# A change to a kernel

A Trainium2 kernel in Tile for eight cores. Each change is traced through the code before it is run; then its result is given, and at the end why.

## The reference

~~~python
import math
import jax, jax.numpy as jnp
from jax import lax
import numpy as np
D_MODEL = 1024
BATCH = 1
SEQ = 1024
DEPTH = 1
CHUNK = 64
Q_BLOCK = 128
HEAD_DIM = 64
DA_HEADS = 4
DA_VDIM = 2 * HEAD_DIM
DA_QK_WIDTH = DA_HEADS * 2 * HEAD_DIM
DA_WIDTH = DA_HEADS * DA_VDIM
SB_HEADS = 8
SB_WIDTH = SB_HEADS * HEAD_DIM
MIX_WIDTH = DA_WIDTH + SB_WIDTH
IN_WIDTH = 2 * DA_QK_WIDTH + DA_WIDTH + 3 * SB_WIDTH
ROPE_THETA = 500000.0
ROPE_DIM = HEAD_DIM // 4
PEER_HEADS = 8
PEER_QDIM = 256
PEER_HALF = PEER_QDIM // 2
N_KEYS = 128
N_EXPERTS = N_KEYS * N_KEYS
PEER_TOPK = 16
PEER_TOKEN_BLOCK = 128
EPS = 1e-6
kernel_name = "hybrid_diffattn_stickbreaking_peer"
def rmsnorm(x, g):
    xf = x.astype(jnp.float32)
    return xf * lax.rsqrt(jnp.mean(xf * xf, axis=-1, keepdims=True) + EPS) * g.astype(jnp.float32)
def rope_tables(seq):
    pos = jnp.arange(seq, dtype=jnp.float32)
    inv_freq = 1.0 / (ROPE_THETA ** (jnp.arange(0, ROPE_DIM, 2, dtype=jnp.float32) / ROPE_DIM))
    ang = pos[:, None] * inv_freq[None, :]
    return jnp.cos(ang), jnp.sin(ang)
def partial_rope(t, cos, sin):
    half = ROPE_DIM // 2
    t1 = t[..., :half]
    t2 = t[..., half:ROPE_DIM]
    return jnp.concatenate([t1 * cos - t2 * sin, t2 * cos + t1 * sin, t[..., ROPE_DIM:]], axis=-1)
def diff_attention(q, k, v, lam, sub_g, lambda_init):
    seq = q.shape[3]
    scale = HEAD_DIM ** -0.5
    outs = []
    for i in range(seq // Q_BLOCK):
        q0 = i * Q_BLOCK
        kend = q0 + Q_BLOCK
        s = jnp.einsum('bhcqd,bhckd->bhcqk', q[:, :, :, q0:kend], k[:, :, :, :kend]) * scale
        qpos = jnp.arange(q0, kend)
        kpos = jnp.arange(kend)
        mask = (kpos[None, :] // CHUNK) <= (qpos[:, None] // CHUNK)
        p = jax.nn.softmax(jnp.where(mask, s, -jnp.inf), axis=-1)
        w = p[:, :, 0] - lam * p[:, :, 1]
        outs.append(jnp.einsum('bhqk,bhkd->bhqd', w, v[:, :, :kend]))
    o = jnp.concatenate(outs, axis=2)
    return rmsnorm(o, sub_g) * (1.0 - lambda_init)
def stick_breaking_attention(q, k, v):
    seq = q.shape[2]
    scale = HEAD_DIM ** -0.5
    outs = []
    for i in range(seq // Q_BLOCK):
        q0 = i * Q_BLOCK
        kend = q0 + Q_BLOCK
        z = jnp.einsum('bhqd,bhkd->bhqk', q[:, :, q0:kend], k[:, :, :kend]) * scale
        qpos = jnp.arange(q0, kend)
        kpos = jnp.arange(kend)
        mask = kpos[None, :] < qpos[:, None]
        log_keep = jnp.where(mask, jax.nn.log_sigmoid(-z), 0.0)
        suffix = lax.cumsum(log_keep, axis=z.ndim - 1, reverse=True)
        log_a = jax.nn.log_sigmoid(z) + (suffix - log_keep)
        a = jnp.where(mask, jnp.exp(log_a), 0.0)
        outs.append(jnp.einsum('bhqk,bhkd->bhqd', a, v[:, :, :kend]))
    return jnp.concatenate(outs, axis=2)
def peer(xn, wq, keys, u, v):
    b, s, d = xn.shape
    t = b * s
    xt = xn.reshape(t, d)
    q = (xt @ wq.astype(jnp.float32)).reshape(t, PEER_HEADS, 2, PEER_HALF)
    sc = jnp.einsum('thcd,hcnd->thcn', q, keys.astype(jnp.float32))
    v1, i1 = lax.top_k(sc[:, :, 0], PEER_TOPK)
    v2, i2 = lax.top_k(sc[:, :, 1], PEER_TOPK)
    cand = (v1[..., :, None] + v2[..., None, :]).reshape(t, PEER_HEADS, PEER_TOPK * PEER_TOPK)
    best, ci = lax.top_k(cand, PEER_TOPK)
    e = (jnp.take_along_axis(i1, ci // PEER_TOPK, axis=-1) * N_KEYS
         + jnp.take_along_axis(i2, ci % PEER_TOPK, axis=-1))
    g = jax.nn.softmax(best, axis=-1)
    nb = t // PEER_TOKEN_BLOCK
    xb = xt.reshape(nb, PEER_TOKEN_BLOCK, d)
    eb = e.reshape(nb, PEER_TOKEN_BLOCK, PEER_HEADS * PEER_TOPK)
    gb = g.reshape(nb, PEER_TOKEN_BLOCK, PEER_HEADS * PEER_TOPK)
    def block(args):
        xx, ee, gg = args
        hid = jnp.einsum('td,tkd->tk', xx, u[ee].astype(jnp.float32))
        act = jax.nn.gelu(hid, approximate=False) * gg
        return jnp.einsum('tk,tkd->td', act, v[ee].astype(jnp.float32))
    out = lax.map(block, (xb, eb, gb))
    return out.reshape(b, s, d)
def setup_float32(seed: int = 0) -> dict:
    key = jax.random.key(0)
    ks = jax.random.split(key, 12)
    f32 = jnp.float32
    nrm = lambda k, shp, sc: jax.random.normal(k, shp, f32) * sc
    return {
        "x": nrm(ks[0], (BATCH, SEQ, D_MODEL), 1.0),
        "norm1_g": 1.0 + nrm(ks[1], (DEPTH, D_MODEL), 0.02),
        "w_in": nrm(ks[2], (DEPTH, D_MODEL, IN_WIDTH), D_MODEL ** -0.5),
        "da_qk_norm_g": 1.0 + nrm(ks[3], (DEPTH, 2, HEAD_DIM), 0.02),
        "da_lambda": nrm(ks[4], (DEPTH, 4, HEAD_DIM), 0.1),
        "da_subln_g": 1.0 + nrm(ks[5], (DEPTH, DA_VDIM), 0.02),
        "w_out": nrm(ks[6], (DEPTH, MIX_WIDTH, D_MODEL), MIX_WIDTH ** -0.5),
        "norm2_g": 1.0 + nrm(ks[7], (DEPTH, D_MODEL), 0.02),
        "peer_wq": nrm(ks[8], (DEPTH, D_MODEL, PEER_HEADS * PEER_QDIM), D_MODEL ** -0.5),
        "peer_keys": nrm(ks[9], (DEPTH, PEER_HEADS, 2, N_KEYS, PEER_HALF), PEER_HALF ** -0.5),
        "peer_u": nrm(ks[10], (DEPTH, N_EXPERTS, D_MODEL), D_MODEL ** -0.5),
        "peer_v": nrm(ks[11], (DEPTH, N_EXPERTS, D_MODEL), PEER_HEADS ** -0.5),
    }
def reference_float32(x, norm1_g, w_in, da_qk_norm_g, da_lambda, da_subln_g, w_out, norm2_g,
              peer_wq, peer_keys, peer_u, peer_v):
    b, s, _ = x.shape
    cos, sin = rope_tables(s)
    splits = [DA_QK_WIDTH, 2 * DA_QK_WIDTH, 2 * DA_QK_WIDTH + DA_WIDTH,
              2 * DA_QK_WIDTH + DA_WIDTH + SB_WIDTH, 2 * DA_QK_WIDTH + DA_WIDTH + 2 * SB_WIDTH]
    h_res = x.astype(jnp.float32)
    for l in range(DEPTH):
        lambda_init = 0.8 - 0.6 * math.exp(-0.3 * l)
        hn = rmsnorm(h_res, norm1_g[l])
        proj = hn @ w_in[l].astype(jnp.float32)
        qa, ka, va, qb, kb, vb = jnp.split(proj, splits, axis=-1)
        qa = qa.reshape(b, s, DA_HEADS, 2, HEAD_DIM).transpose(0, 2, 3, 1, 4)
        ka = ka.reshape(b, s, DA_HEADS, 2, HEAD_DIM).transpose(0, 2, 3, 1, 4)
        va = va.reshape(b, s, DA_HEADS, DA_VDIM).transpose(0, 2, 1, 3)
        qa = partial_rope(rmsnorm(qa, da_qk_norm_g[l, 0]), cos, sin)
        ka = partial_rope(rmsnorm(ka, da_qk_norm_g[l, 1]), cos, sin)
        lp = da_lambda[l].astype(jnp.float32)
        lam = jnp.exp(jnp.sum(lp[0] * lp[1])) - jnp.exp(jnp.sum(lp[2] * lp[3])) + lambda_init
        oa = diff_attention(qa, ka, va, lam, da_subln_g[l], lambda_init)
        qb = qb.reshape(b, s, SB_HEADS, HEAD_DIM).transpose(0, 2, 1, 3)
        kb = kb.reshape(b, s, SB_HEADS, HEAD_DIM).transpose(0, 2, 1, 3)
        vb = vb.reshape(b, s, SB_HEADS, HEAD_DIM).transpose(0, 2, 1, 3)
        ob = stick_breaking_attention(qb, kb, vb)
        mix = jnp.concatenate([oa.transpose(0, 2, 1, 3).reshape(b, s, DA_WIDTH),
                               ob.transpose(0, 2, 1, 3).reshape(b, s, SB_WIDTH)], axis=-1)
        h_res = h_res + mix @ w_out[l].astype(jnp.float32)
        h_res = h_res + peer(rmsnorm(h_res, norm2_g[l]), peer_wq[l], peer_keys[l], peer_u[l], peer_v[l])
    return h_res.astype(x.dtype)
_drawn_inputs = setup_float32
def setup_float32(seed=0):
    import zlib
    import numpy as np
    out = dict(_drawn_inputs(seed))
    spreads = {}
    factors = {'da_lambda': 126.824, 'da_subln_g': 2.898, 'norm2_g': 4.259}
    for name, (base, spread) in spreads.items():
        noise = np.random.default_rng([zlib.crc32(name.encode()), seed]).standard_normal(out[name].shape)
        drawn = base * np.exp(spread * noise) if base else spread * noise
        out[name] = __import__('jax').numpy.asarray(drawn.astype(out[name].dtype))
    for name, factor in factors.items():
        out[name] = (out[name] * factor).astype(out[name].dtype)
    return out
def setup_inputs():
    return {k: jnp.asarray(v).astype(jnp.bfloat16) for k, v in setup_float32(0).items()}
def reference(**inputs):
    out = reference_float32(**{k: v.astype(jnp.float32) for k, v in inputs.items()})
    return jax.tree.map(lambda v: v.astype(jnp.bfloat16), out)
~~~

## The kernel

This version passes the check below. Parts that the changes do not touch are left out, as marked.

~~~python
import math
from contextlib import ExitStack
import ml_dtypes
import numpy as np
from concourse import bass, mybir
from concourse.kernels.custom_comms.mesh import (
    tile_mesh_allgather_device,
    tile_mesh_alltoall_device,
    tile_mesh_reducescatter_device,
)
BF = mybir.dt.bfloat16
F32 = mybir.dt.float32
U32 = mybir.dt.uint32
I32 = mybir.dt.int32
AF = mybir.ActivationFunctionType
OP = mybir.AluOpType
AX = mybir.AxisListType
GROUPS = [list(range(8))]
EPS = 1e-6
NEG = -1e30
def input_shard_spec():
    ax = ("core_a", "core_b", "hbm")
    return {
        "peer_u": (None, ax, None),
        "peer_v": (None, ax, None),
    }
def _consts():
# ... lines 28 to 41 left out
    for k, v in parts.items():
        sl[k] = (cur, cur + v.shape[1])
        cur += v.shape[1]
    data = np.concatenate([v.astype(np.float32) for v in parts.values()], axis=1).astype(ml_dtypes.bfloat16)
    pos = np.arange(1024, dtype=np.float32)
    inv = (1.0 / (500000.0 ** (np.arange(0, 16, 2, dtype=np.float32) / 16))).astype(np.float32)
# ... lines 48 to 57 left out
    for j in range(8):
        dm[0, 1 + j] = np.where((tok // 128 == j) & (tok % 128 < 64), NEG, 0.0)
        dm[1, 1 + j] = np.where((tok // 128 == j) & (tok % 128 >= 64), 1.0, 0.0)
    return data, dm.astype(ml_dtypes.bfloat16), sl, cs, rows.astype(np.float32).astype(ml_dtypes.bfloat16), off
def kernel(tc, ins, outs):
    nc = tc.nc
# ... lines 64 to 73 left out
    hdram = nc.dram_tensor("hres_scratch", [128, 1024], F32)
    ncc = cdata.shape[1]
    sy, sc, ve, te, gp = nc.sync, nc.scalar, nc.vector, nc.tensor, nc.gpsimd
    pid = nc.sync.partition_id()
    with ExitStack() as st:
        pers = st.enter_context(tc.sbuf_pool(name="pers", bufs=1))
        cst = pers.tile([128, ncc], BF, name="cst")
        def C(name, lo=0, hi=None):
            a, b = csl[name]
            return cst[:, a + lo : (b if hi is None else a + hi)]
        uT = pers.tile([128, 8, 2048], BF, name="uT")
        wq = pers.tile([128, 8, 2048], BF, name="wq", tag="wqv")
        keysT = pers.tile([128, 1, 2048], BF, name="keysT")
        xn2T = pers.tile([128, 8, 128], BF, name="xn2T")
        hres = pers.tile([128, 1024], F32, name="hres")
        small = pers.tile([128, 64], F32, name="small")
        irep = pers.tile([128, 128, 16], BF, name="irep")
        epsb = pers.tile([128, 1], F32, name="epsb")
        ve.memset(epsb[:], EPS)
        sc.preload_act_table_set("natural_log_exp_and_others")
        with tc.sbuf_pool(name="att", bufs=1) as att, tc.sbuf_pool(name="att2", bufs=2) as att2, tc.psum_pool(name="psa", bufs=2) as psp:
            def ps2(dt=F32, n=1024):
                return psp.tile([128, n], dt, name="ps", tag="ps")
            def ps1(dt=F32, n=512):
                return psp.tile([128, n], dt, name="po", tag="po", bufs=4)
            def ps1b():
                return psp.tile([128, 512], F32, name="pa", tag="ps")
            def pst():
                return psp.tile([128, 512], BF, name="pt", tag="ps")
            g1 = att.tile([128, 8], BF, name="g1")
            gqk = att.tile([128, 1], BF, name="gqk")
            wS = att.tile([128, 8, 448], BF, name="wS")
            xT = pers.tile([128, 8, 1024], BF, name="xT", tag="xa")
            lpt = att.tile([128, 256], BF, name="lpt")
            subg = att.tile([128, 128], BF, name="subg")
            g2row = att.tile([128, 1024], BF, name="g2row")
            onesd = att.tile([128, 128], BF, name="onesd")
            wrm = att.tile([128, 512], BF, name="wrm")
            csT = att.tile([128, 2, 1024], F32, name="csT", tag="t_cs")
            xown = att.tile([128, 1024], BF, name="xown")
            wo = att.tile([128, 8, 1024], BF, name="wo")
            a2rs = att.tile([128, 8, 64], BF, name="a2rs")
            a2rd = att.tile([128, 8, 128], BF, name="a2rd")
            ve.memset(onesd[:], 1.0 / 1024)
            ve.memset(wrm[:], 0.0)
            qa = att.tile([128, 1024], BF, name="qa")
            ka = att.tile([128, 1024], BF, name="ka")
            gp.memset(qa[64:128, :], 0.0)
            gp.memset(ka[64:128, :], 0.0)
            gp.memset(csT[:, 0, :], 1.0)
            gp.memset(csT[:, 1, :], 0.0)
            cols = [
                (128, 64, 1536 + pid * 64),
# ... lines 127 to 135 left out
            def load_w(o, n, s):
                sy.dma_start(
                    out=wS[:, :, o : o + n],
                    in_=w_in[:, bass.ds(s, n)].rearrange("(c p) n -> p c n", p=128),
                )
# ... lines 141 to 160 left out
            sy.dma_start(out=wq[:, :, 0:1024], in_=wqv[:, :, 0:1024])
            def warm(n):
                pw = ps1()
                for k in range(n):
                    ins_ = te.matmul(pw[:], lhsT=wrm[:, 0:128], rhs=wrm[:], start=True, stop=True)
                    tc.keep_in_program_order(ins_)
            warm(30)
            g1f = att.tile([128, 8], F32, name="g1f")
            def fold(eng, lo, hi, cs):
                for c in cs:
                    if eng is sc:
                        sc.activation(wS[:, c, lo:hi], wS[:, c, lo:hi], AF.Copy, scale=g1f[:, c : c + 1])
                    else:
                        eng.tensor_scalar(out=wS[:, c, lo:hi], in0=wS[:, c, lo:hi], scalar1=g1f[:, c : c + 1], scalar2=None, op0=OP.mult)
            def chunks(lo):
                r = []
                while lo < 1024:
                    hi = min(1024, (lo // 512 + 1) * 512)
                    r.append((lo, hi))
                    lo = hi
                return r
            def mm(o, l, r, start, stop):
                te.matmul(o, lhsT=l, rhs=r, start=start, stop=stop, skip_group_check=True)
            rbc = att.tile([128, 1024], F32, name="rbc", tag="t_rbc")
            rT = att.tile([128, 8], F32, name="rT")
            qkb = att.tile([128, 2, 1024], BF, name="qkb", tag="t_x")
            gqf = att.tile([128, 1], F32, name="gqf")
            rotg = att.tile([128, 128], BF, name="rotg")
            vAB = att.tile([128, 8, 196], BF, name="vAB")
            a2ss = att.tile([128, 8, 64], BF, name="a2ss")
            a2sd = att.tile([128, 8, 128], BF, name="a2sd")
            qb2 = att.tile([128, 1024], BF, name="qb2", tag="t_racc")
            nmb = att.tile([128, 8], BF, name="nmb")
            rz = att.tile([128, 8], F32, name="rz")
            toff = [sum(1024 - 128 * bb for bb in range(b)) for b in range(8)]
            tri_n = toff[7] + 128
            def tv(t, b, lo, hi):
                return t[:, toff[b] + lo - b * 128 : toff[b] + hi - b * 128]
            spT = att.tile([128, tri_n], BF, name="spT")
            nm2 = att.tile([128, 4, 2], F32, name="nm2")
            qb, kb = qkb[:, 0, :], qkb[:, 1, :]
            gp.memset(qkb[0:64, 0, :], 0.0)
            gp.memset(qkb[0:64, 1, :], -1.0)
            gp.memset(qb2[0:64], 0.0)
            gp.memset(vAB[:, :, 192:193], 1.0)
            half = [slice(0, 512), slice(512, 1024)]
            def squares(hf, engs):
                sq = []
                for c2 in range(4):
                    q = att2.tile([128, 2, 512], BF, name=f"sq{c2 % 2}")
                    xs = xT[:, 2 * c2 : 2 * c2 + 2, half[hf]]
                    if engs[c2] is sc:
                        sc.activation(q[:], xs, AF.Square)
                    else:
                        engs[c2].tensor_mul(out=q[:], in0=xs, in1=xs)
                    sq.append(q)
                return sq
            def stats(hf, sq, ks=(0, 1)):
                pss = ps1()
                for k in ks:
                    ve.tensor_add(out=sq[2 * k][:], in0=sq[2 * k][:], in1=sq[2 * k + 1][:])
                    for c in range(2):
                        te.matmul(pss[:], lhsT=onesd[:], rhs=sq[2 * k][:, c, :], start=k == ks[0] and c == 0, stop=k == ks[1] and c == 1)
                return pss
            def stats_out(hf, pss):
                lnr = att2.tile([128, 512], F32, name="lnr")
                sc.activation(lnr[:], pss[:], AF.Ln, bias=epsb[:])
                sc.activation(rbc[:, half[hf]], lnr[:], AF.Exp, scale=-0.5)
            def project(hf, o, pa):
                for c in range(8):
                    te.matmul(pa[:, 0:512], lhsT=wS[:, c, o * 128 : o * 128 + 128], rhs=xT[:, c, half[hf]], start=c == 0, stop=c == 7)
            def scale_rows(hf, pa, *prev):
                prev = prev or None
                ts = half[hf]
                qkr = att2.tile([128, 512], F32, name="qkr")
                ve.tensor_mul(out=qkr[:], in0=pa[:, 0:512], in1=rbc[:, ts])
                qnb = att2.tile([128, 512], BF, name="qnb", tag="sqn")
                sc.copy(qnb[:], qkr[:])
                sqq = att2.tile([128, 512], BF, name="sqq", tag="sqn")
                sc.activation(sqq[:], qkr[:], AF.Square)
                t1 = att2.tile([128, 512], F32, name="t1")
                if prev is not None:
                    rope_add(prev[0], prev[1])
                    k_out(0, prev[0], prev[2])
                sc.activation(t1[:], qkr[:], AF.Copy, scale=gqf[:])
                gp.tensor_mul(out=t1[:], in0=t1[:], in1=csT[:, 0, ts])
                return qnb, sqq, t1
            def sb_rows(hf, pa):
                ts = half[hf]
                ve.scalar_tensor_tensor(out=qkb[64:128, 0, ts], in0=pa[0:64, 0:512], scalar=0.125, in1=rbc[0:64, ts], op0=OP.mult, op1=OP.mult)
                ve.tensor_mul(out=qkb[64:128, 1, ts], in0=pa[64:128, 0:512], in1=rbc[64:128, ts])
            def head_mm(qnb, sqq):
                pr, pq = ps1(), ps1()
                te.matmul(pr[:], lhsT=rotg[:], rhs=qnb[:], start=True, stop=True)
                te.matmul(pq[:], lhsT=C("bones"), rhs=sqq[:], start=True, stop=True)
                return pr, pq
            def head_rn(pq):
                rn = att2.tile([128, 512], F32, name="rn", tag="lnr")
                sc.activation(rn[:], pq[:], AF.Ln, bias=epsb[:])
                sc.activation(rn[:], rn[:], AF.Exp, scale=-0.5)
                return rn
            def rope_sin(hf, pr):
                t2 = att2.tile([128, 512], F32, name="t2", bufs=1)
                ve.tensor_mul(out=t2[:], in0=pr[:], in1=csT[:, 1, half[hf]])
                return t2
            def rope_add(t1, t2):
                ve.tensor_add(out=t1[:], in0=t1[:], in1=t2[:])
            def token_stats(sq):
                pr_ = ps1()
                for i in range(4):
                    for k in range(2):
                        for c in range(2):
                            mm(pr_[:, i : i + 1], sq[2 * k][:, c, i * 128 : i * 128 + 128], onesd[:, 0:1], k == 0 and c == 0, k == 1 and c == 1)
                return pr_
            def token_rms(hf, pr_):
                r4 = rT[:, hf * 4 : hf * 4 + 4]
                sc.activation(r4, pr_[:, 0:4], AF.Ln, bias=epsb[:])
                sc.activation(r4, r4, AF.Exp, scale=-0.5)
            def q_out(hf, t1, rn):
                ve.tensor_mul(out=qa[0:64, half[hf]], in0=t1[0:64], in1=rn[0:64])
            def k_out(hf, t1, rn):
                gp.tensor_mul(out=ka[0:64, half[hf]], in0=t1[64:128], in1=rn[64:128])
            units = [(6, 7), (4, 5), (3,), (2,), (1,), (0,)]
            def span(u):
                if u == (6, 7):
                    return ps2(), {6: -768, 7: -640}, 0
                if u == (4, 5):
                    return ps2(), {4: -512, 5: -128}, 0
                return ps2(), {u[0]: 0}, u[0] * 128
            def unit_out(t, u, p, p0):
                n = sum(1024 - b * 128 for b in u)
                return t[:, toff[u[0]] : toff[u[0]] + n], p[:, p0 : p0 + n]
            def softplus(u):
                pz, z0, p0 = span(u)
                for b in u:
                    for lo, hi in chunks(b * 128):
                        dg = lo == b * 128
                        o = z0[b]
                        mm(pz[:, lo + o : hi + o], kb[:, b * 128 : b * 128 + 128], qb[:, lo:hi], True, not dg)
                        if dg:
                            mm(pz[:, lo + o : lo + o + 128], C("ident"), C("msb"), False, True)
                dst, src = unit_out(spT, u, pz, p0)
                sc.activation(dst, src, AF.Softplus)
            def rowmax(i):
                kend = i * 128 + 128
                for hf_, (lo, hi) in enumerate(((0, min(512, kend)), (512, kend))):
                    if hi <= lo:
                        continue
                    pS = ps1()
                    mm(pS[:, 0 : hi - lo], qa[:, i * 128 : i * 128 + 128], ka[:, lo:hi], True, True)
                    dst = nmb[:, i : i + 1] if i < 4 else nm2[:, i - 4, hf_ : hf_ + 1]
                    ve.tensor_reduce(out=dst, in_=pS[:, 0 : hi - lo], axis=AX.X, op=OP.max, negate=True)
            def maxrow(hf):
                if hf:
                    ve.tensor_tensor(out=nmb[:, 4:8], in0=nm2[:, :, 0], in1=nm2[:, :, 1], op=OP.min)
                pm = ps1()
                for i in range(4):
                    mm(pm[64:65, i * 128 : i * 128 + 128], nmb[:, hf * 4 + i : hf * 4 + i + 1], C("ident"), True, True)
                ve.tensor_copy(qa[64:65, half[hf]], pm[64:65, :])
            vps = {}
            def values(b):
                if b % 2 == 0:
                    vps[b // 2] = ps1()
                o = (b % 2) * 192
                for c in range(8):
                    mm(vps[b // 2][:, o : o + 192], xT[:, c, b * 128 : b * 128 + 128], wS[:, c, 256:448], c == 0, c == 7)
            def values_out(j):
                for b in (2 * j, 2 * j + 1):
                    o = (b % 2) * 192
                    sc.activation(vAB[:, b, 0:192], vps[j][:, o : o + 192], AF.Copy, scale=rT[:, b : b + 1])
            def sb_weights(u):
                pz, z0, p0 = span(u)
                for b in reversed(u):
                    qx, qo = (qb, qb2) if b % 2 else (qb2, qb)
                    if b < 7:
                        lo, n = (b + 1) * 128, 896 - b * 128
                        fo_ = att2.tile([64, 1024], BF, name="fold", tag="qkr")
                        ve.tensor_add(out=fo_[:, 0:n], in0=tv(spT, b + 1, lo, 1024)[0:64], in1=tv(spT, b + 1, lo, 1024)[64:128])
                        ve.tensor_add(out=qx[0:64, lo:], in0=qo[0:64, lo:], in1=fo_[:, 0:n])
                    o = z0[b]
                    for lo, hi in chunks(b * 128):
                        dg = lo == b * 128
                        mm(pz[:, lo + o : hi + o], kb[:, b * 128 : b * 128 + 128], qx[:, lo:hi], True, False)
                        if dg:
                            mm(pz[:, lo + o : lo + o + 128], C("ident"), C("msb"), False, False)
                        mm(pz[:, lo + o : hi + o], C("negtri"), tv(spT, b, lo, hi), False, True)
                dst, src = unit_out(aT, u, pz, p0)
                sc.activation(dst, src, AF.Exp)
            def da_exp(u):
                pS, z0, p0 = span(u)
                for b in u:
                    o = z0[b]
                    for lo, hi in chunks(b * 128):
                        mm(pS[:, lo + o : hi + o], ka[:, b * 128 : b * 128 + 128], qa[:, lo:hi], True, True)
                dst, src = unit_out(pT, u, pS, p0)
                sc.activation(dst, src, AF.Exp, scale=0.125)
            MS = mybir.EngineType
            cx = ExitStack()
            cc = cx.enter_context(tc.collective(replica_groups=GROUPS, shared_outs=[a2rs[:], a2rd[:]], sems=2))
            with tc.manual_schedule(engines={MS.Activation, MS.DVE, MS.Pool, MS.PE}):
                ve.tensor_copy(g1f[:], g1[:])
                fold(ve, 0, 256, range(8))
                ve.tensor_copy(gqf[:], gqk[:])
                pa00, pa01 = ps1b(), ps1b()
                project(0, 0, pa00)
                sq = squares(0, (ve, sc, ve, sc))
                pss = stats(0, sq)
                pt0 = token_stats(sq)
                stats_out(0, pss)
                project(0, 1, pa01)
                pa10 = ps1()
                project(1, 0, pa10)
                token_rms(0, pt0)
                sq = squares(1, (ve, gp, ve, sc))
                ve.tensor_scalar(out=rotg[:], in0=C("rot"), scalar1=gqf[:], scalar2=None, op0=OP.mult)
                fold(gp, 256, 448, range(2))
                qnb, sqq, t10 = scale_rows(0, pa00)
                pss = stats(1, sq, (1, 0))
                pr0, pq0 = head_mm(qnb, sqq)
                fold(sc, 256, 448, range(2, 5))
                stats_out(1, pss)
                pa11 = ps1b()
# ... lines 383 to 385 left out
                t2 = rope_sin(0, pr0)
                fold(ve, 256, 448, range(5, 8))
                qnb, sqq, t11 = scale_rows(1, pa10, t10, t2, rn0)
                pt1 = token_stats(sq)
                values(0)
                q_out(0, t10, rn0)
                sb_rows(1, pa11)
                pr1, pq1 = head_mm(qnb, sqq)
                rn1 = head_rn(pq1)
                token_rms(1, pt1)
                values(1)
                t2 = rope_sin(1, pr1)
                rope_add(t11, t2)
                q_out(1, t11, rn1)
                k_out(1, t11, rn1)
                gp.tensor_copy(qb2[64:128, :], qb[64:128, :])
                softplus(units[0])
                softplus(units[1])
                values_out(0)
                values(2)
                values(3)
                values_out(1)
                rowmax(0)
                rowmax(1)
                softplus(units[2])
                rowmax(2)
                softplus(units[3])
                rowmax(3)
                values(4)
                values(5)
                values_out(2)
                softplus(units[4])
                rowmax(4)
                maxrow(0)
                softplus(units[5])
                rowmax(5)
                values(6)
                values(7)
                values_out(3)
                sc.preload_act_table_set("natural_log_exp_and_others")
                aT = att.tile([128, tri_n], BF, name="aT")
                rowmax(6)
                sb_weights(units[0])
                rowmax(7)
                sb_weights(units[1])
                maxrow(1)
                for u in units[2:]:
                    sb_weights(u)
                lpr = att.tile([128, 128], F32, name="lpr")
                lv = lpt[:].rearrange("p (a b d) -> p a b d", a=2, b=2)
                ve.tensor_mul(out=lpr[:].rearrange("p (a d) -> p a d", a=2), in0=lv[:, :, 0, :], in1=lv[:, :, 1, :])
                ls = small[:, 0:2]
                ve.reduce_sum(out=ls, in_=lpr[:].rearrange("p (a d) -> p a d", a=2), axis=AX.X)
                le = small[:, 2:4]
                sc.activation(le, ls, AF.Exp)
                neglam = small[:, 4:5]
                ve.tensor_tensor(out=neglam, in0=le[:, 1:2], in1=le[:, 0:1], op=OP.subtract)
                ve.tensor_scalar(out=neglam, in0=neglam, scalar1=-0.2, scalar2=None, op0=OP.add)
                ve.tensor_scalar(out=subg[:], in0=subg[:], scalar1=0.8, scalar2=None, op0=OP.mult)
                pT = pers.tile([128, tri_n], BF, name="pT", tag="xa")
                po = None
                def da_out(i):
                    nonlocal po
                    if i % 3 == 0:
                        po = ps1()
                    o = (i % 3) * 129
                    for b in range(i + 1):
                        mm(po[:, o : o + 129], tv(pT, b, i * 128, i * 128 + 128), vAB[:, b, 64:193], b == 0, b == i)
                    if i % 3 == 2 or i == 7:
                        i0, i1 = i - i % 3, i + 1
                        pv3 = po[:, 0:387].rearrange("p (i f) -> p i f", i=3)[:, 0 : i1 - i0, :]
                        ve.reciprocal(rz[:, i0:i1], pv3[:, :, 128])
                        ve.tensor_tensor(out=a2sd[:, i0:i1, :], in0=pv3[:, :, 0:128], in1=rz[:, i0:i1].unsqueeze(2).to_broadcast([128, i1 - i0, 128]), op=OP.mult)
                da_exp((0,))
                da_exp((1,))
                pvs = psp.tile([128, 8, 64], F32, name="pv", tag="po", bufs=4)
                for i in range(8):
                    for b in range(i + 1):
                        mm(pvs[:, i, :], tv(aT, b, i * 128, i * 128 + 128), vAB[:, b, 0:64], b == 0, b == i)
                ve.tensor_copy(a2ss[:], pvs[:])
                inc = cc.remote_dma_broadcast_einops(a2rs[:], a2ss[:], remote_sem=cc.sems[0], rearrange="R P S F -> S P R F")
# ... lines 467 to 480 left out
            xnall = pers.tile([128, 8, 8, 128], BF, name="xnall", tag="xa")
            xnf = xnall[:].rearrange("p r c t -> p r (c t)")
            cx = ExitStack()
            cc = cx.enter_context(tc.collective(replica_groups=GROUPS, shared_outs=[xnf], sems=1, stream="ag"))
            mixT = att.tile([128, 8, 128], BF, name="mixT")
            ph = [ps1(), ps1()]
            for d in range(2):
                mm(ph[d][:], C("ident"), xown[:, d * 512 : d * 512 + 512], True, False)
            pt = pst()
            mixb = att.tile([128, 512], BF, name="mixb")
            sc.copy(mixb[:].rearrange("p (h f) -> p h f", h=8), a2rs[:])
            for c in range(4):
                te.transpose(pt[:, c * 128 : c * 128 + 128], mixb[:, c * 128 : c * 128 + 128], C("ident"))
            sc.copy(mixT[:, 4:8, :].rearrange("p c t -> p (c t)"), pt[:])
            for d in range(2):
                for c in range(4, 8):
                    mm(ph[d][:], mixT[:, c, :], wo[:, c, d * 512 : d * 512 + 512], False, False)
            warm(8)
            oa = att.tile([128, 4, 128], F32, name="oa", tag="t_oa")
            rv = a2rd[:].rearrange("p (h c) f -> p h c f", c=2)
            for h in (0, 2):
                ve.scalar_tensor_tensor(out=oa[:, h : h + 2], in0=rv[:, h : h + 2, 1, :], scalar=neglam, in1=rv[:, h : h + 2, 0, :], op0=OP.mult, op1=OP.add)
            oasq = att.tile([128, 4, 128], F32, name="oasq", tag="t_racc")
            ms = small[:, 8:12]
            for h in range(2):
                sc.activation(oasq[:, h, :], oa[:, h, :], AF.Square, accum_out=ms[:, h : h + 1])
                if h == 0:
                    tc.keep_in_program_order(sc.dma_start(out=wq[:, :, 1024:2048], in_=wqv[:, :, 1024:2048]))
            ve.tensor_mul(out=oasq[:, 2:4], in0=oa[:, 2:4], in1=oa[:, 2:4])
            ve.reduce_sum(out=ms[:, 2:4], in_=oasq[:, 2:4], axis=AX.X)
            sc.activation(ms, ms, AF.Ln, scale=1.0 / 128, bias=epsb[:])
            sc.activation(ms, ms, AF.Exp, scale=-0.5)
            mix = att.tile([128, 512], BF, name="mix")
            ve.tensor_tensor(out=oa[:], in0=oa[:], in1=subg[:].unsqueeze(1).to_broadcast([128, 4, 128]), op=OP.mult)
            for g in range(2):
                pt = pst()
                for h in (g, g + 2):
                    hs = slice(h * 128, h * 128 + 128)
                    if g == 0:
                        ve.tensor_scalar(out=mix[:, hs], in0=oa[:, h, :], scalar1=ms[:, h : h + 1], scalar2=None, op0=OP.mult)
                    else:
                        sc.activation(mix[:, hs], oa[:, h, :], AF.Copy, scale=ms[:, h : h + 1])
                    te.transpose(pt[:, h // 2 * 128 : h // 2 * 128 + 128], mix[:, hs], C("ident"))
                dst = mixT[:, g:4:2, :]
                src = pt[:, 0:256].rearrange("p (c t) -> p c t", c=2)
                if g == 0:
                    ve.tensor_copy(dst, src)
                else:
                    sc.copy(dst, src)
            hsq = att.tile([128, 1024], BF, name="hsq", tag="t_rbc")
            hg = att.tile([128, 1024], F32, name="hg", tag="t_cs")
            ss = small[:, 12:15]
            for d in range(2):
                sl = slice(d * 512, d * 512 + 512)
                for c in (0, 2, 1, 3):
                    mm(ph[d][:], mixT[:, c, :], wo[:, c, sl], False, c == 3)
                sc.activation(hsq[:, sl], ph[d][:], AF.Square, accum_out=ss[:, d : d + 1])
                if d == 0:
                    ve.tensor_scalar(out=ss[:, 2:3], in0=ss[:, 0:1], scalar1=1.0 / 1024, scalar2=EPS, op0=OP.mult, op1=OP.add)
                ve.tensor_mul(out=hg[:, sl], in0=ph[d][:], in1=g2row[:, sl])
            rs = ss[:, 1:2]
            sc.activation(rs, rs, AF.Ln, scale=1.0 / 1024, bias=ss[:, 2:3])
            sc.activation(rs, rs, AF.Exp, scale=-0.5)
            warm(8)
            xn = att.tile([128, 1024], BF, name="xn", tag="t_x")
            for c0, c1 in ((0, 5), (5, 8)):
                sl = slice(c0 * 128, c1 * 128)
                pt = psp.tile([128, 640], BF, name="pt", tag="ps")
                if c0 == 0:
                    ve.tensor_scalar(out=xn[:, sl], in0=hg[:, sl], scalar1=rs, scalar2=None, op0=OP.mult)
                else:
                    sc.activation(xn[:, sl], hg[:, sl], AF.Copy, scale=rs)
                for c in range(c0, c1):
                    te.transpose(pt[:, (c - c0) * 128 : (c - c0) * 128 + 128], xn[:, c * 128 : c * 128 + 128], C("ident"))
                dst = xn2T[:, c0:c1, :].rearrange("p c t -> p (c t)")
                if c0 == 0:
                    ve.tensor_copy(dst, pt[:, 0 : (c1 - c0) * 128])
                else:
                    sc.copy(dst, pt[:, 0 : (c1 - c0) * 128])
            for d in range(2):
                ve.tensor_copy(hres[:, d * 512 : d * 512 + 512], ph[d][:])
        pb = st.enter_context(tc.sbuf_pool(name="peer", bufs=1))
        psp = st.enter_context(tc.psum_pool(name="psb", bufs=2))
        def psq(dt=F32, n=512):
            return psp.tile([128, n], dt, name="ps", tag="ps", bufs=4)
        def psu():
            return psp.tile([128, 1024], F32, name="pu", tag="pu")
        hid = pb.tile([128, 16, 1024], BF, name="hid")
        idxT = pb.tile([128, 3, 128], BF, name="idxT")
        hq = pb.tile([128, 8, 128], F32, name="hq")
        inc = cc.remote_dma_broadcast_einops(xnf, xn2T[:].rearrange("p c t -> p (c t)"), remote_sem=cc.sems[0], repeat="R P F -> S P R F")
        cc.wait_inc(cc.sems[0], inc, acquire=[xnf])
        cx.close()
        with tc.sbuf_pool(name="rt", bufs=1) as rt:
            cdec = rt.tile([128, 4096], BF, name="cdec")
            for a in range(16):
                gp.memset(cdec[:, a * 128 : a * 128 + 128], float(offs[a]))
                gp.memset(cdec[:, 2048 + a * 128 : 2176 + a * 128], float(a))
            qT = rt.tile([128, 2, 16, 128], BF, name="qT")
            scs = rt.tile([128, 16, 128], F32, name="scs")
            def scores(grp):
                pk = psq()
                for j in range(4):
                    bl = grp * 4 + j
                    for lv_ in range(2):
                        mm(pk[:, j * 128 : j * 128 + 128], qT[:, lv_, bl, :], keysT[:, 0, bl * 128 : bl * 128 + 128], lv_ == 0, lv_ == 1)
                sc.copy(scs[:, grp * 4 : grp * 4 + 4, :].rearrange("p a t -> p (a t)"), pk[:])
            for grp in range(4):
# ... lines 589 to 598 left out
                if grp == 2:
                    tc.keep_in_program_order(sc.dma_start(out=hdram[:, :], in_=hres[:]))
                    tc.keep_in_program_order(sc.dma_start(out=irep[:].rearrange("p a b -> p (a b)"), in_=rowdram[:].partition_broadcast(128)))
            scores(3)
            vS = pers.tile([128, 16, 1024], BF, name="vS", tag="wqv")
            sy.dma_start(out=vS[:], in_=pv.rearrange("(b p) d -> p b d", p=128))
            vals = rt.tile([128, 16, 16], F32, name="vals")
            idx = rt.tile([128, 16, 16], U32, name="idx")
# ... lines 607 to 615 left out
            cand = rt.tile([128, 8, 96], F32, name="cand")
            for a in range(4):
                nb = 16 if a < 2 else 8
                o = a * 16 if a < 2 else 32 + (a - 2) * 8
                ve.tensor_tensor(out=cand[:, :, o : o + nb], in0=v2[:, :, 0:nb], in1=v1[:, :, a : a + 1].to_broadcast([128, 8, nb]), op=OP.add)
            for b in range(4):
# ... lines 622 to 627 left out
            idf = rt.tile([128, 16, 16], BF, name="idf")
            gp.tensor_copy(idf[:], idx[:])
            iv = idf[:].rearrange("p (h c) k -> p h c k", c=2)
            di = rt.tile([128, 8, 16], BF, name="di")
            gp.tensor_copy(di[:, :, 0:1], iv[:, :, 0, 0:1])
            gp.tensor_tensor(out=di[:, :, 1:16], in0=iv[:, :, 0, 1:16], in1=iv[:, :, 0, 0:15], op=OP.subtract)
            rep = rt.tile([128, 2, 16, 128], BF, name="rep")
            for h in range(8):
                gp.tensor_copy(rep[:, 0, :, h * 16 : h * 16 + 16], di[:, h, :].unsqueeze(2).to_broadcast([128, 16, 16]))
                gp.tensor_copy(rep[:, 1, :, h * 16 : h * 16 + 16], iv[:, h, 1, :].unsqueeze(2).to_broadcast([128, 16, 16]))
            best = rt.tile([128, 8, 16], F32, name="best")
            ci = rt.tile([128, 8, 16], U32, name="ci")
# ... lines 640 to 646 left out
            gx = rt.tile([128, 8, 16], F32, name="gx")
            ve.tensor_tensor(out=gx[:], in0=best[:], in1=best[:, :, 0:1].to_broadcast([128, 8, 16]), op=OP.subtract)
            sc.activation(gx[:].rearrange("p h k -> p (h k)"), gx[:].rearrange("p h k -> p (h k)"), AF.Exp)
            lst = rt.tile([128, 3, 128], BF, name="lst")
            cb = rt.tile([128, 128], BF, name="cb")
            cif = ci[:].rearrange("p h k -> p (h k)")
            ve.tensor_copy(cb[:], cif)
            w1 = rt.tile([128, 128], F32, name="w1")
            w2 = rt.tile([128, 128], F32, name="w2")
            ve.tensor_scalar(out=w1[:], in0=cb[:], scalar1=48.0, scalar2=4.0, op0=OP.is_lt, op1=OP.mult)
            ve.tensor_scalar(out=w2[:], in0=cb[:], scalar1=32.0, scalar2=8.0, op0=OP.is_lt, op1=OP.mult)
            wi = rt.tile([128, 128], U32, name="wi")
            ve.scalar_tensor_tensor(out=wi[:], in0=w1[:], scalar=3.0, in1=w2[:], op0=OP.add, op1=OP.add)
            ve.tensor_tensor(out=wi[:], in0=wi[:], in1=cif, op=OP.bitwise_and)
            bb = rt.tile([128, 128], BF, name="bb")
            ve.tensor_copy(bb[:], wi[:])
            for side in range(2):
                src = cb if side == 0 else bb
                mk = rt.tile([128, 16, 128], BF, name="mk", tag="mk")
                ve.tensor_tensor(
                    out=mk[:],
                    in0=src[:].unsqueeze(1).to_broadcast([128, 16, 128]),
                    in1=cdec[:, side * 2048 : side * 2048 + 2048].rearrange("p (a k) -> p a k", a=16),
                    op=OP.is_ge if side == 0 else OP.is_equal,
                )
                ve.tensor_mul(out=mk[:], in0=mk[:], in1=rep[:, side])
                m2 = rt.tile([128, 8, 128], BF, name="m2", tag="m2")
                ve.tensor_add(out=m2[:], in0=mk[:, 0::2, :], in1=mk[:, 1::2, :])
                m3 = rt.tile([128, 4, 128], BF, name="m3", tag="m3")
                ve.tensor_add(out=m3[:], in0=m2[:, 0::2, :], in1=m2[:, 1::2, :])
                m4 = rt.tile([128, 2, 128], BF, name="m4", tag="m4")
                ve.tensor_add(out=m4[:], in0=m3[:, 0::2, :], in1=m3[:, 1::2, :])
                ve.tensor_add(out=lst[:, side, :], in0=m4[:, 0, :], in1=m4[:, 1, :])
            gs = small[:, 16:24]
            ve.reduce_sum(out=gs, in_=gx[:], axis=AX.X)
            ve.reciprocal(gs, gs)
            ve.tensor_tensor(out=lst[:, 2, :].rearrange("p (h k) -> p h k", h=8), in0=gx[:], in1=gs.unsqueeze(2).to_broadcast([128, 8, 16]), op=OP.mult)
# ... lines 684 to 688 left out
        def gates(q):
            gsend = gt.tile([128, 128, 32], BF, name="gsend")
            grecv = gt.tile([128, 8, 512], BF, name="grecv", bufs=4)
            for g in range(2):
                t0 = q * 32 + g * 16
                def col(a):
                    return idxT[:, a, t0 : t0 + 16].unsqueeze(1).to_broadcast([128, 128, 16])
                o1 = gt.tile([128, 128, 16], BF, name="o1")
                o2 = gt.tile([128, 128, 16], BF, name="o2")
# ... lines 698 to 705 left out
            tile_mesh_alltoall_device(tc, grecv[:], gsend[:].rearrange("p (s i) t -> p s (i t)", s=8), replica_groups=GROUPS, stream="gates")
            return grecv
        def apply(q, grecv):
            for i4 in range(4):
                sl = slice(i4 * 4, i4 * 4 + 4)
                for g in range(2):
                    gv = grecv[:].rearrange("p r (i g t) -> p g i r t", i=16, g=2)[:, g]
                    lo = (2 * q + g) * 128
                    hv = hid[:, :, lo : lo + 128].rearrange("p i (r t) -> p i r t", r=8)
                    ve.tensor_mul(out=hv[:, sl], in0=hv[:, sl], in1=gv[:, sl])
        grecvs = [gates(q) for q in range(4)]
        for eb in range(16):
# ... lines 718 to 722 left out
            if eb == 0:
                tc.keep_in_program_order(sc.dma_start(out=hq[:], in_=hdram[:, :].rearrange("(q t) (a f) -> (t a) q f", q=8, a=8)))
        for q in range(4):
            apply(q, grecvs[q])
        io = pers.tile([128, 16384], BF, name="io", tag="uT")
# ... lines 728 to 730 left out
        with tc.manual_schedule(engines={mybir.EngineType.Pool}):
            for g0, ng in [(g, 1) for g in range(8)]:
                part = parts[:, g0 * 1024 : (g0 + ng) * 1024].rearrange("p (a g f) -> p a g f", a=8, g=ng)
                for g in range(ng):
# ... lines 735 to 741 left out
                    for d in range(2):
                        pv2 = po[d][:].rearrange("p (a f) -> p a f", a=4)
                        dst = part[:, 4 * d : 4 * d + 4, g, :]
                        if d == 0:
                            ve.tensor_copy(dst, pv2)
                        else:
                            sc.copy(dst, pv2)
                n = ng * 128
                red = gt.tile([128, 256], BF, name="red")
                tile_mesh_reducescatter_device(tc, red[:, 0:n], part.rearrange("p a g f -> p (a g f)"), "R (S t) (a e) -> S (t a) e", sizes={"t": 16, "a": 8}, replica_groups=GROUPS)
                fo = gt.tile([128, 256], BF, name="fo")
                gp.tensor_add(out=fo[:, 0:n], in0=red[:, 0:n], in1=hq[:, g0 : g0 + ng, :].rearrange("p g f -> p (g f)"))
                ev = evs[:, g0 * 1024 : (g0 + ng) * 1024].rearrange("p (r e) -> p r e", r=8)
                tile_mesh_allgather_device(tc, ev, fo[:, 0:n], "R P F -> S P R F", replica_groups=GROUPS, stream="out")
# ... lines 756 to 758 left out
~~~

## The check

Each version is built for the chip and then run in the instruction-level simulator with its race detector on. The run must end, and the outputs must be finite and agree with the reference within bounds. A version can fail by a data race, a semaphore race, a deadlock, NaN or inf, wrong values, a read of memory that it has not written, or a refusal by the build. The simulator fills memory that was never written with NaN and refuses most reads of bytes that still belong to an earlier tile. Tile gives a tile its slot at its first write; tiles of one tag take their slots in the order in which the code first writes them, while other ready work may be reordered; a deadlock over slots is found when the kernel is built. The race detector takes semaphore waits and drains, with what follows from them, as order. Queue order serves between TensorE's matmuls and transposes, except in the row-tile case below; on another engine it does not order a compute instruction's write after an earlier compute instruction's read, whatever the distance. It also counts as data races, when nothing orders them, two engines on one PSUM bank and 32-partition quadrant, reads included; two matmuls from different row tiles of one tiling mode into one bank and quadrant; and two Pool instructions in which different Q7 cores both read or both write the same 16 partitions, the cores being counted from each operand's start partition. A wait on an engine's compute instruction covers its earlier compute instructions. Most reads of SBUF or PSUM bytes last written under another tensor's name are refused, padding included.

## Change 1, to the kernel above

~~~diff
--- before.py
+++ after.py
@@ -190,6 +190,7 @@
             a2ss = att.tile([128, 8, 64], BF, name="a2ss")
             a2sd = att.tile([128, 8, 128], BF, name="a2sd")
             qb2 = att.tile([128, 1024], BF, name="qb2", tag="t_racc")
+            qb3 = att.tile([128, 1024], BF, name="qb3")
             nmb = att.tile([128, 8], BF, name="nmb")
             rz = att.tile([128, 8], F32, name="rz")
             toff = [sum(1024 - 128 * bb for bb in range(b)) for b in range(8)]
@@ -202,6 +203,7 @@
             gp.memset(qkb[0:64, 0, :], 0.0)
             gp.memset(qkb[0:64, 1, :], -1.0)
             gp.memset(qb2[0:64], 0.0)
+            gp.memset(qb3[0:64], 0.0)
             gp.memset(vAB[:, :, 192:193], 1.0)
             half = [slice(0, 512), slice(512, 1024)]
             def squares(hf, engs):
@@ -328,15 +330,19 @@
                 for b in (2 * j, 2 * j + 1):
                     o = (b % 2) * 192
                     sc.activation(vAB[:, b, 0:192], vps[j][:, o : o + 192], AF.Copy, scale=rT[:, b : b + 1])
+            def key_fold(b, eng):
+                lo, n = (b + 1) * 128, 896 - b * 128
+                f = att2.tile([64, 1024], BF, name="fold", tag="qkr")
+                eng.tensor_add(out=f[:, 0:n], in0=tv(spT, b + 1, lo, 1024)[0:64], in1=tv(spT, b + 1, lo, 1024)[64:128])
+                return f
+            def key_sum(b, f):
+                lo, n = (b + 1) * 128, 896 - b * 128
+                qx, qo = (qb3, qb2) if b % 2 else (qb2, qb3)
+                ve.tensor_add(out=qx[0:64, lo:], in0=qo[0:64, lo:], in1=f[:, 0:n])
             def sb_weights(u):
                 pz, z0, p0 = span(u)
                 for b in reversed(u):
-                    qx, qo = (qb, qb2) if b % 2 else (qb2, qb)
-                    if b < 7:
-                        lo, n = (b + 1) * 128, 896 - b * 128
-                        fo_ = att2.tile([64, 1024], BF, name="fold", tag="qkr")
-                        ve.tensor_add(out=fo_[:, 0:n], in0=tv(spT, b + 1, lo, 1024)[0:64], in1=tv(spT, b + 1, lo, 1024)[64:128])
-                        ve.tensor_add(out=qx[0:64, lo:], in0=qo[0:64, lo:], in1=fo_[:, 0:n])
+                    qx = qb if b == 7 else (qb3 if b % 2 else qb2)
                     o = z0[b]
                     for lo, hi in chunks(b * 128):
                         dg = lo == b * 128
@@ -359,12 +365,13 @@
             cc = cx.enter_context(tc.collective(replica_groups=GROUPS, shared_outs=[a2rs[:], a2rd[:]], sems=2))
             with tc.manual_schedule(engines={MS.Activation, MS.DVE, MS.Pool, MS.PE}):
                 ve.tensor_copy(g1f[:], g1[:])
-                fold(ve, 0, 256, range(8))
+                fold(ve, 0, 128, range(8))
                 ve.tensor_copy(gqf[:], gqk[:])
                 pa00, pa01 = ps1b(), ps1b()
                 project(0, 0, pa00)
                 sq = squares(0, (ve, sc, ve, sc))
                 pss = stats(0, sq)
+                fold(ve, 128, 256, range(8))
                 pt0 = token_stats(sq)
                 stats_out(0, pss)
                 project(0, 1, pa01)
@@ -399,6 +406,7 @@
                 q_out(1, t11, rn1)
                 k_out(1, t11, rn1)
                 gp.tensor_copy(qb2[64:128, :], qb[64:128, :])
+                gp.tensor_copy(qb3[64:128, :], qb[64:128, :])
                 softplus(units[0])
                 softplus(units[1])
                 values_out(0)
@@ -415,6 +423,9 @@
                 values(5)
                 values_out(2)
                 softplus(units[4])
+                for b in (6, 5):
+                    key_sum(b, key_fold(b, ve))
+                f4 = key_fold(4, ve)
                 rowmax(4)
                 maxrow(0)
                 softplus(units[5])
@@ -426,11 +437,22 @@
                 aT = att.tile([128, tri_n], BF, name="aT")
                 rowmax(6)
                 sb_weights(units[0])
+                key_sum(4, f4)
+                f3 = key_fold(3, ve)
                 rowmax(7)
                 sb_weights(units[1])
                 maxrow(1)
-                for u in units[2:]:
-                    sb_weights(u)
+                key_sum(3, f3)
+                f2 = key_fold(2, ve)
+                sb_weights(units[2])
+                key_sum(2, f2)
+                f1 = key_fold(1, ve)
+                sb_weights(units[3])
+                key_sum(1, f1)
+                f0 = key_fold(0, ve)
+                sb_weights(units[4])
+                key_sum(0, f0)
+                sb_weights(units[5])
                 lpr = att.tile([128, 128], F32, name="lpr")
                 lv = lpt[:].rearrange("p (a b d) -> p a b d", a=2, b=2)
                 ve.tensor_mul(out=lpr[:].rearrange("p (a d) -> p a d", a=2), in0=lv[:, :, 0, :], in1=lv[:, :, 1, :])
@@ -495,19 +517,19 @@
             for d in range(2):
                 for c in range(4, 8):
                     mm(ph[d][:], mixT[:, c, :], wo[:, c, d * 512 : d * 512 + 512], False, False)
-            warm(8)
+            warm(6)
             oa = att.tile([128, 4, 128], F32, name="oa", tag="t_oa")
             rv = a2rd[:].rearrange("p (h c) f -> p h c f", c=2)
             for h in (0, 2):
                 ve.scalar_tensor_tensor(out=oa[:, h : h + 2], in0=rv[:, h : h + 2, 1, :], scalar=neglam, in1=rv[:, h : h + 2, 0, :], op0=OP.mult, op1=OP.add)
             oasq = att.tile([128, 4, 128], F32, name="oasq", tag="t_racc")
             ms = small[:, 8:12]
-            for h in range(2):
+            ve.tensor_mul(out=oasq[:, 3], in0=oa[:, 3], in1=oa[:, 3])
+            ve.reduce_sum(out=ms[:, 3:4], in_=oasq[:, 3], axis=AX.X)
+            for h in range(3):
                 sc.activation(oasq[:, h, :], oa[:, h, :], AF.Square, accum_out=ms[:, h : h + 1])
                 if h == 0:
                     tc.keep_in_program_order(sc.dma_start(out=wq[:, :, 1024:2048], in_=wqv[:, :, 1024:2048]))
-            ve.tensor_mul(out=oasq[:, 2:4], in0=oa[:, 2:4], in1=oa[:, 2:4])
-            ve.reduce_sum(out=ms[:, 2:4], in_=oasq[:, 2:4], axis=AX.X)
             sc.activation(ms, ms, AF.Ln, scale=1.0 / 128, bias=epsb[:])
             sc.activation(ms, ms, AF.Exp, scale=-0.5)
             mix = att.tile([128, 512], BF, name="mix")
@@ -558,7 +580,7 @@
                 else:
                     sc.copy(dst, pt[:, 0 : (c1 - c0) * 128])
             for d in range(2):
-                ve.tensor_copy(hres[:, d * 512 : d * 512 + 512], ph[d][:])
+                tc.keep_in_program_order(ve.tensor_copy(hres[:, d * 512 : d * 512 + 512], ph[d][:]))
         pb = st.enter_context(tc.sbuf_pool(name="peer", bufs=1))
         psp = st.enter_context(tc.psum_pool(name="psb", bufs=2))
         def psq(dt=F32, n=512):
~~~

### Trace

**1. The hunks, in order.**
- H1: new tile `qb3`, [128,1024] BF, pool `att`, its own tag, 2048 bytes per partition.
- H2: Pool memset of `qb3[0:64]`.
- H3: `sb_weights` loses the fold and the running sum; `key_fold` (tag `qkr`, `att2`, 2 slots) and `key_sum` (`qb2`/`qb3`) replace them.
- H4: the VectorE weight fold is split into columns 0:128 and 128:256, the second half after `stats(0, sq)`.
- H5: Pool copies `qb[64:128]` to `qb3[64:128]`.
- H6, H7: calls of `key_fold`/`key_sum` among `softplus`, `rowmax`, `maxrow`, `sb_weights`.
- H8: `warm(8)` becomes `warm(6)`; squares of heads 0–2 go to ScalarE, head 3 to VectorE (`oa`, `oasq`, `ms`).
- H9: `keep_in_program_order` around the two `hres` copies.

**2. Space for `qb3`.** The total is large, so it is added in bytes.
- `pers`: `uT` 32768, `wqv` 32768, `keysT` 4096, `xn2T` 2048, `hres` 4096, `small` 256, `irep` 4096, `epsb` 32, tag `xa` 16384: 96544. The printed names in `cst` (ident, rot, bones, negtri, msb), if 128 columns each, add 1280: 97824.
- `att`: `wS` 7168, `lpt` 512, `subg` 256, `g2row` 2048, `onesd` 256, `wrm` 1024, `csT` 8192, `xown` 2048, `wo` 16384, `a2rs` 1024, `a2rd` 2048, `qa`+`ka` 4096, `rbc` 4096, `qkb` 4096, `rotg` 256, `vAB` 3136, `a2ss` 1024, `a2sd` 2048, `qb2` 2048, `spT` and `aT` 4608·2 = 9216 each, `lpr` 512, `mixT` 2048, `mixb` 1024, `oa` 2048, `mix` 1024: 86848. Eight small tiles padded to 32 add 256, and `qb3` adds 2048: 89152.
- `att2`: `sq0`, `sq1` 8192, `lnr` 4096, `qkr` 4096, `sqn` 2048, `t1` 4096, `t2` 2048: 24576.
- Sum: 211552. The Trainium skill's SBUF page gives about 208 KiB usable. The printed tiles fit with about 1,200 bytes left. `_consts` is partly left out, and so are some lines of the attention phase; their bytes cannot be counted. The printed sum shows no overflow, but the margin is thin.

**3. Who writes `qb3` before its first read?** `gp.memset(qb3[0:64], 0.0)` covers the lower half in all 1024 columns. `gp.tensor_copy(qb3[64:128, :], qb[64:128, :])` covers the upper half, after `sb_rows(1, pa11)`; the first-half `sb_rows` call must be in the left-out lines, as `qb2` needs it too. The first read of the lower half is `key_sum(6, ...)`; the first matmul on `qb3` is `sb_weights((4, 5))` at b=5. Both come later in the code. Both operands of the copy are SBUF, legal for Pool. The `qb2` and `qb3` copies read `qb` from start partition 64, hence with the same Q7 cores on the same partitions, and memset and copy write disjoint halves. No core conflict among these.

**4. Do the running sums hold the same values?** The old code alternated `qb` and `qb2`.
- b=6: lo=896, n=128, `qx=qb2`, `qo=qb3`. `qb3[896:]` is zero, so `qb2[896:]` = fold of block 7. The matmul reads `qb2[768:1024]`, where 768:896 is zero.
- b=5: lo=768, n=256. `qb3[768:]` = `qb2[768:]` + fold of block 6; 768:896 of `qb2` is still zero. The read from 640 meets zeros in 640:768.
- b=4: lo=640, `qb2[640:]` = `qb3[640:]` + fold of block 5.
- b=3: lo=512, `qb3` = `qb2` + fold of block 4.
- b=0: lo=128, n=896, `qb2[128:]` = `qb3[128:]` + fold of block 1; columns 0:128 stay zero.

b=7 reads `qb`, whose lower half stays at its memset zero. Same operands, same BF roundings as before.

**5. Is a sum overwritten before its matmul is traced?** `sb_weights(units[0])`, blocks 7 and 6, reads `qb` and `qb2`; `key_sum(4, f4)`, which rewrites `qb2`, follows it. `sb_weights(units[1])` reads `qb3` (b=5) and `qb2` (b=4); `key_sum(3, f3)` comes after it. Then each pair is sum 2 after units[2], sum 1 after units[3], sum 0 after units[4]. So each matmul sees its own sum. The TensorE read against the later VectorE write is a dependency on one named tile, for which Tile makes the semaphore.

**6. Are the `spT` blocks written when folded?** The folds of 6, 5, 4 read blocks 7, 6, 5, from `softplus(units[0])` and `softplus(units[1])`. Folds 3 to 0 read blocks 4, 3, 2, 1; the last comes from `softplus(units[4])`, before every fold. Could the early sums disturb `softplus(units[5])`? It reads `kb` and `qb`, and nothing now writes `qb` after the projections.

**7. Can the `qkr` slots deadlock?** Two slots, 2048 bytes for both shapes. f6 and f5 take both; f4 takes f6's, after `key_sum(6)` has read it. f4 lives across `rowmax(4)` to `rowmax(6)`. f3's first write follows `key_sum(4, f4)` and takes f5's slot, already read. Each next fold follows the last sum. Every wait points to an earlier instruction. Only columns 0:n are read, and those were written.

**8. VectorE hang rule.** `key_fold` reads `spT[0:64]` and `spT[64:128]`: two SBUF inputs starting in different quadrants, and the later input's quadrant is 2. The Vector engine page of the Trainium skill says a later instruction sharing that second-read quadrant can hang if nothing waits in between. The next such instruction is the next `key_fold`, and a `key_sum` reading the first fold's output stands in between with its wait. After f4 come `rowmax` reductions from PSUM and `maxrow` copies; `nm2` inputs both start in quadrant 0. Tile inserts the waits in any case.

**9. The split weight fold.** `project(0, 0)` uses columns 0:128, folded before it. `project(0, 1)` is the first printed user of 128:256 and follows `fold(ve, 128, 256, range(8))`. `project(1, 0)` uses 0:128. All eight chunks are scaled once. The squares read `xT`, not `wS`, so no operation needed the old place.

**10. The head squares.** `ms[:, 3:4]` comes from VectorE over `oasq[:, 3]`; `accum_out` fills columns 0, 1, 2. All four are written before the `Ln`. `oa[:, 2:4]` exists by then. `oasq` takes `qb2`'s slot by tag `t_racc`, and `qb2`'s last reader is the matmul at b=0, earlier. Does the in-place `oa` times `subg` race with the third Square? It is a write after reads of a named tile, so it is tracked.

**11. `warm(6)` and the `hres` order.** The warm bank has no reader; two fewer matmuls change no result. The pinned copies stand after every writer of `ph` and before the `hdram` DMA reading `hres`, so the pin agrees with the data flow.

**12. Weighing.** No race, stale read or slot cycle was found. The riskiest new access is the matmul on `qb2` at b=6 beside the early `key_sum(4)`; it closes because `sb_weights(units[0])` is traced before `key_sum(4, f4)`. The remaining doubt is the thin space margin in step 2. The forecast is that the version passes.

Verdict before the run: it passes the check (chance of passing: 87 in 100).

### Result

The version passed the check.

## Why change 1 passed

A near version gave wrong values:

~~~text
AssertionError: relative error 2.207571e-01 > 2e-2
assert 0.22075707596254632 < 0.02
~~~

From that version to this one:

~~~diff
--- before.py
+++ after.py
@@ -343,5 +343,5 @@
                 pz, z0, p0 = span(u)
                 for b in reversed(u):
-                    qx = qb3 if b % 2 else qb2
+                    qx = qb if b == 7 else (qb3 if b % 2 else qb2)
                     o = z0[b]
                     for lo, hi in chunks(b * 128):
@@ -424,9 +424,9 @@
                 values_out(2)
                 softplus(units[4])
-                for b in (6, 5, 4):
+                for b in (6, 5):
                     key_sum(b, key_fold(b, ve))
+                f4 = key_fold(4, ve)
                 rowmax(4)
                 maxrow(0)
-                f3 = key_fold(3, ve)
                 softplus(units[5])
                 rowmax(5)
@@ -438,9 +438,11 @@
                 rowmax(6)
                 sb_weights(units[0])
+                key_sum(4, f4)
+                f3 = key_fold(3, ve)
                 rowmax(7)
                 sb_weights(units[1])
                 maxrow(1)
+                key_sum(3, f3)
                 f2 = key_fold(2, ve)
-                key_sum(3, f3)
                 sb_weights(units[2])
                 key_sum(2, f2)
~~~

`qb2` and `qb3` each serve several blocks in turn, so a running sum is right only while the matmul that needs it is traced before the next rewrite of that tile. The code decides this: Tile orders accesses as traced and cannot tell that a sum came too early.

The easiest break is at blocks 7 and 6. In the near version the loop `for b in (6, 5, 4)` ran `key_sum(4)` before `sb_weights(units[0])`. By then `qb2` held the folds of blocks 7, 6 and 5, while block 6 needs fold 7 alone, in columns 896:1024. Block 7 also read `qb3`, where 896:1024 held folds 7 and 6 in place of zeros. The lower key rows are -1, so these sums are subtracted inside `AF.Exp`: finite but wrong, as `relative error 2.207571e-01 > 2e-2` says. The share of each misread is not run.

The passing version closes both. `qx = qb if b == 7 else (qb3 if b % 2 else qb2)` gives block 7 the zero rows of `qb`, and `key_sum(4, f4)` follows `sb_weights(units[0])`. Each later sum likewise follows the matmuls that read the tile it rewrites.

On a chip. No chip run of this version is shown, and a pass in the simulator leaves that open.

The trace in hindsight. The forecast was right. Step 5 decided it, with step 4 for block 7: it placed `key_sum(4, f4)` after the reads of `qb` and `qb2`, and step 12 named that same access as the riskiest. The near version failed there and at block 7. Step 8 is wrong on one point: after `f3` the next instruction that can share the second-read quadrants is not a `key_fold` but the `OP.min` over `nm2` in `maxrow(1)`, whose 128 partitions include quadrants 2 and 3 wherever they start. Its conclusion stands by its last sentence, since Tile makes such an instruction wait. Recounted: 96544 + 1280 for `pers`, 89152 for `att`, 24576 for `att2`, 211552 in all, about 1,200 under the about 208 KiB. Step 2 assumed the width of `cst` and left out unprinted tiles; the pass settles that the space suffices. Step 3 inferred the first-half `sb_rows` call from left-out lines, and step 9 spoke of printed users alone. The slot order in step 7 is settled by the build.

To carry over. When running sums that alternate between two tiles are computed ahead of the matmuls that use them, list for each block which sum its tile holds at the traced read, including the first block, which needs zero. Tracked dependencies keep the traced order but do not correct it.
